# A change to a kernel

A Trainium2 kernel in raw Bass. Each change is traced through the code before it is run; then its result is given, and at the end why.

## The inputs

From the reference program:

~~~python
D_MODEL = 1024
BATCH = 1
SEQ = 1024
DEPTH = 2
HEAD_DIM = 64
N_HEADS_A = 8
N_HEADS_B = 8
W_A = N_HEADS_A * HEAD_DIM
W_B = N_HEADS_B * HEAD_DIM
DILATED_PAIRS = ((128, 1), (512, 4), (2048, 16))
DSW_BLOCK = 64
GRID_W = 64
NA_ROWS = 8
NA_COLS = 16
NA_COL_BLOCK = 16
NA_COL_REGION = NA_COL_BLOCK + NA_COLS
N_HEADS_C = D_MODEL // (2 * HEAD_DIM)
DIFF_BLOCK = 128
D_FF = -(-8 * D_MODEL // (3 * 256)) * 256
RMS_EPS = 1e-6
SUBLN_EPS = 1e-5
kernel_name = "hybrid_dilated_natten_diffattn_encoder"
_drawn_inputs = setup_inputs
def setup_inputs(seed: int = 0) -> dict:
    key = jax.random.key(seed)
    ks = jax.random.split(key, 24)
    f32 = jnp.float32
    def w(k, shape, fan_in):
        return jax.random.normal(k, shape, f32) * fan_in ** -0.5
    def gain(k, n):
        return 1.0 + 0.02 * jax.random.normal(k, (n,), f32)
    D = D_MODEL
    WC = N_HEADS_C * 2 * HEAD_DIM
    return {
        "x": jax.random.normal(ks[0], (BATCH, SEQ, D), f32),
        "a0_norm": gain(ks[1], D),
        "a0_w_in": w(ks[2], (D, 3 * W_A + 3 * W_B), D),
        "a0_w_out": w(ks[3], (W_A + W_B, D), W_A + W_B),
        "a0_rpb": 0.1 * jax.random.normal(ks[4], (N_HEADS_B, 2 * NA_ROWS - 1, 2 * NA_COLS - 1), f32),
        "f0_norm": gain(ks[5], D),
        "f0_w_gate": w(ks[6], (D, D_FF), D),
        "f0_w_up": w(ks[7], (D, D_FF), D),
        "f0_w_down": w(ks[8], (D_FF, D), D_FF),
        "a1_norm": gain(ks[9], D),
        "a1_w_qkv": w(ks[10], (D, 3 * WC), D),
        "a1_w_out": w(ks[11], (WC, D), WC),
        "a1_lam_q1": 0.1 * jax.random.normal(ks[12], (HEAD_DIM,), f32),
        "a1_lam_k1": 0.1 * jax.random.normal(ks[13], (HEAD_DIM,), f32),
        "a1_lam_q2": 0.1 * jax.random.normal(ks[14], (HEAD_DIM,), f32),
        "a1_lam_k2": 0.1 * jax.random.normal(ks[15], (HEAD_DIM,), f32),
        "a1_subln": gain(ks[16], 2 * HEAD_DIM),
        "f1_norm": gain(ks[17], D),
        "f1_w_gate": w(ks[18], (D, D_FF), D),
        "f1_w_up": w(ks[19], (D, D_FF), D),
        "f1_w_down": w(ks[20], (D_FF, D), D_FF),
        "final_norm": gain(ks[21], D),
    }
def setup_inputs(seed=0):
    import zlib
    import numpy as np
    out = dict(_drawn_inputs(seed))
    spreads = {}
    factors = {'a0_norm': 5.161,
     'a0_rpb': 4.173,
     'f0_norm': 2.894,
     'a1_norm': 3.099,
     'a1_lam_q2': 200.0,
     'a1_subln': 26.054,
     'f1_norm': 14.59,
     'final_norm': 20.719}
    for name, (base, spread) in spreads.items():
        noise = np.random.default_rng([zlib.crc32(name.encode()), seed]).standard_normal(out[name].shape)
        drawn = base * np.exp(spread * noise) if base else spread * noise
        out[name] = __import__('jax').numpy.asarray(drawn.astype(out[name].dtype))
    for name, factor in factors.items():
        out[name] = (out[name] * factor).astype(out[name].dtype)
    return out
~~~

## The kernel

This version passes the check below. Parts that the changes do not touch are left out, as marked.

~~~python
import math
import numpy as np
import concourse.bass as bass
from concourse import mybir
D = 1024
T = 1024
KC = D // 128
DH = 64
F = 2816
FT = F // 128
NP = 8
NQ = T // 128
# ... lines 13 to 17 left out
BIAS_W = T + (NQ - 1) * 128
# ... lines 19 to 25 left out
def key_tiles(kind, n):
    if kind != "B":
        return 0, NQ
    lo = max(0, min(2 * n - ROWS // 2, 2 * NQ - ROWS))
    hi = max(0, min(2 * n + 1 - ROWS // 2, 2 * NQ - ROWS)) + ROWS
    return lo // 2, (hi + 1) // 2 - lo // 2
def bias_start(kind, n):
    if kind != "B":
        return 128 * (NQ - 1 - n)
    first = 2 * key_tiles("B", n)[0] - 2 * n
    if key_tiles("B", n)[1] == 5:
        return (EDGE_ROWS + first + 4) * GRID
    return (first + 6) * GRID
def build(nc, x_in, wstrips, wdown, gains, subln, lams, ali_a, ali_c, tab_b, out):
# ... lines 40 to 58 left out
    RT = sb("RT", [128, 2, NQ])
# ... lines 60 to 62 left out
    KS = sb("KS", [128, 2, 2, T], f32r)
    QR = sb("QR", [128, 2, T])
    VS = sb("VS", [128, 2, NQ, 256], f32r)
    BIAS = sb("BIAS", [128, 2, 2, BIAS_W])
    AT = sb("AT", [128, 2, NQ, 2, 256], f32r)
# ... lines 68 to 78 left out
    place[0] = shared
    YL = sb("YL", [128, 2, T])
    YH = sb("YH", [128, KC, T], f32r)
    YO = sb("YO", [128, KC, T], f32r)
    assert place[0] <= nc.sbuf_usable_end
    place[0] = shared
    DR = sb("DR", [128, 1024])
    DS = sb("DS", [128, 2, 1024], f32r)
    SIL = sb("SIL", [128, T])
    UT = sb("UT", [128, T])
    PROD = sb("PROD", [128, T])
    AH = sb("AH", [128, T], f32r)
    AL = sb("AL", [128, T], f32r)
    y_dram = nc.dram_tensor("y_scratch", [KC, 128, T], f32, kind="Internal").ap()
    x_dram = nc.dram_tensor("x_scratch", [128, KC, T], f32, kind="Internal").ap()
    PS = nc.alloc_psum_tensor("PS", [128, 8, 512], f32)
    S_BANK, T_BANK, PV_BANK, FILL_BANK = (0, 2), 4, 6, 7
# ... lines 96 to 101 stand in the diff
        if kind == "C" and n % 2:
            return BIAS[:, 0, 1, 0:w]
        return E0[:, 0:w]
    def f(ap):
        return ap.bitcast(f32)
    S = {}
    for name in ("ones_ready ident_ready gains_full consts_ready lam_ready acc_zero "
                 "raw_full0 raw_full1 w_hi w_lo "
                 "x_full0 x_full1 x_full2 x_full3 x_saved "
                 "sq_done xhi_done xlo_done sadd ssq_done sqrt_done rinv_done spread_done rstd_done "
                 "fill_done fill_evac kmul_done khi_done tv_done vhi_done vlo_done "
                 "xy_act xy_dve bias_full0 bias_full1 bneg_done qk_done ttr_done exp_done rec_done "
                 "p0_ready p1_ready c1_ready escaled t_done hi_done lo_done pv_done y_copy y_done "
                 "y_out0 y_out1 yl_full0 yl_full1 yhi_done ylo_done ysq_done yssq_done ysqrt_done yrec_done yspread_done ynorm_done "
                 "dve_passed pool_passed op_done op_free g_done u_done gmul_done sil_done umul_done prod_done ahi_done alo_done "
                 "d_full d_hi d_lo d_done d_free xy_zero out_ready out_full").split():
        S[name] = nc.alloc_semaphore(name)
    def unit(P, n, m, kind):
        return 8 * P + 2 * (n // 2) + m if kind != "C" else 64 + 4 * (P - 8) + n // 2
    def t_count(P, n, m, kind):
        return 16 * P + 2 * n + m + 1 if kind != "C" else 128 + 8 * (P - 8) + n + 1
    def iterations(eng, body, head, layer):
        if layer == 0:
            with eng.Fori(0, 2) as i:
                head(2 * i, 0, "A")
                body(2 * i, 0, "A", "A", True)
                body(2 * i + 1, 1, "A", "AB", False)
            head(4, 0, "B")
            for P in range(4, 8):
                body(P, P % 2, "B", "B" if P < 7 else None, P < 7)
        else:
            head(8, 0, "C")
            with eng.Fori(0, 3) as i:
                for par in range(2):
                    body(8 + 2 * i + par, par, "C", "C", True)
            body(14, 0, "C", "C", True)
            body(15, 1, "C", None, False)
# ... lines 139 to 149 stand in the diff
    def strip_of(P, layer):
        return 3 * P if layer == 0 else 3 * P + (W_ATTN[1] - 24)
    def sync_program(e):
        def raw(w):
            for x in range(2):
                if not (isinstance(w, int) and w == 0):
                    e.wait_ge(S["w_lo"], 2 * w + x - 1)
                e.dma_start(WR[:, x, :], wstrips[w, x]).then_inc(S[f"raw_full{x}"], 16)
        def load_x(src):
            for c in range(4):
                e.dma_start(X[:, 2 * c:2 * c + 2, :], src[:, 2 * c:2 * c + 2, :]).then_inc(S[f"x_full{c}"], 16)
        def bias(P, par, kind):
            e.wait_ge(S["ttr_done"], 1 + 16 * (P - 1) if not isinstance(P, int) or P else 1)
            if kind == "C":
                e.dma_start(BIAS[:, par, 0, :], ali_c[P - 8]).then_inc(S[f"bias_full{par}"], 16)
            else:
                src, w = (ali_a, BIAS_W) if kind == "A" else (tab_b, TAB_B)
                pair = P if kind == "A" else P - 4
                e.dma_start(BIAS[:, par, :, 0:w], src[pair]).then_inc(S[f"bias_full{par}"], 16)
        def attention(layer):
            P0 = 8 * layer
            kind = "AC"[layer]
            w0 = strip_of(P0, layer)
            raw(w0 + 2)
            e.wait_ge(S["rstd_done"], 2 * layer + 1)
            bias(P0, 0, kind)
            raw(w0 + 3)
            raw(w0 + 4)
            def body(P, par, kind, nxt, looks):
                if nxt is None:
# ... lines 180 to 182 left out
                if nxt != "AB":
                    bias(P + 1, 1 - par, nxt)
                raw(w + 6)
                raw(w + 7)
            if layer == 0:
                with e.Fori(0, 2) as i:
                    for par in range(2):
# ... lines 190 to 193 left out
                        e.dma_start(BIAS[:, 1 - par, :, :], ali_a[P + 1]).then_inc(S[f"bias_full{1 - par}"], 16)
                        raw(w + 6)
                        raw(w + 7)
                for P in range(4, 8):
                    body(P, P % 2, "B", "B" if P < 7 else None, True)
# ... lines 199 to 250 left out
    def pool_program(e):
# ... lines 252 to 258 left out
        def norm1(P, n, kind):
# ... lines 260 to 262 left out
            e.tensor_scalar(E1[:, n % 2, 0:128 * nk], E1[:, n % 2, 0:128 * nk], ST[:, n % 2, 5:6], None,
                            ALU.mult).then_inc(S["p1_ready"], 1)
        def head(P, par, kind):
            norm1(P, 0, kind)
        def body(P, par, kind, nxt, looks):
            for n in range(NQ):
                if n < NQ - 1:
# ... lines 270 to 273 left out
    def act_program(e):
        def w_split(w, slot, used=None):
            if used:
                e.wait_ge(S[used[0]], used[1])
            for x in range(2):
                e.wait_ge(S[f"raw_full{x}"], 16 * w + 16)
                e.activation(WS[:, slot, 0, 512 * x:512 * x + 512], WR[:, x, :], ACT.Copy).then_inc(S["w_hi"], 1)
        def prep_chunk(N, j, b):
# ... lines 282 to 284 left out
            if N < 4:
                e.activation(HH[:, j, :], X[:, j, :], ACT.Copy, scale=GAIN[:, N, bass.ds(j, 1)]).then_inc(S["xhi_done"], 1)
        def root(N):
            e.wait_ge(S["ssq_done"], N + 1)
            e.activation(RT[:, 0, :], PS[:, SSQ_BANK, 0:NQ], ACT.Sqrt, scale=1.0 / D,
                         bias=EPS[:, 0:1]).then_inc(S["sqrt_done"], 1)
        def rstd(N):
            e.wait_ge(S["spread_done"], N + 1)
            e.activation(RSTD[:, :], banks(SSQ_BANK, 2), ACT.Copy).then_inc(S["rstd_done"], 1)
        def xy(P, par, n):
            e.wait_ge(S["fill_evac"], 6 * P + (5 if n < 4 else 6))
            e.wait_ge(S["qk_done"], 1 + 16 * P + 2 * n)
            q = QR[:, par, 128 * n:128 * n + 128]
            e.activation(XY[0:64, 0, :], q[0:64], ACT.Copy).then_inc(S["xy_act"], 1)
            e.activation(XY[64:128, 1, :], q[64:128], ACT.Copy).then_inc(S["xy_act"], 1)
        def exp(P, n, m, kind):
            k0, nk = key_tiles(kind, n)
            e.wait_ge(S["ttr_done"], 1 + 16 * P + 2 * n + m + 1)
            t = e_tile(kind, n, m, 128 * nk)
            e.activation(t, t, ACT.Exp, scale=-1.0, bias=ST[:, n % 2, m:m + 1],
                         accum_out=ST[:, n % 2, 2 + m:3 + m]).then_inc(S["exp_done"], 1)
# ... lines 306 to 316 stand in the diff
                dst = VS[:, par, 4 * vv:4 * vv + 4, 0:128]
                src = PS[:, PV_BANK, :].rearrange("p (k d) -> p k d", k=4)
            else:
                dst = VS[:, par, 4 * vv:4 * vv + 4, :].rearrange("p k (m s d) -> p k m s d", m=2, s=2)[:, :, :, 0, :]
                src = PS[:, PV_BANK, :].rearrange("p (k m d) -> p k m d", k=4, m=2)
            e.activation(dst, src, ACT.Copy).then_inc(S["vhi_done"], 1)
        def hi(P, n, m, kind):
            k0, nk = key_tiles(kind, n)
            b = m if kind != "C" else (n // 2) % 2
            e.wait_ge(S["t_done"], t_count(P, n, m, kind))
            e.wait_ge(S["pv_done"], unit(P, n, m, kind) + 1)
            c = 128 * (n % 2)
            e.activation(AT[:, b, k0:k0 + nk, 0, c:c + 128],
                         banks(T_BANK, 2)[:, 0:128 * nk].rearrange("p (k q) -> p k q", k=nk),
                         ACT.Copy).then_inc(S["hi_done"], 1)
        def y_copy(P, n, m, kind):
            u = unit(P, n, m, kind)
            e.wait_ge(S["pv_done"], u + 3)
            e.wait_ge(S[f"y_out{m}"], 1 + 64 * P + 16 * (n // 2))
            e.activation(YS[0:64, m, :], PS[64:128, PV_BANK, 0:256], ACT.Copy).then_inc(S["y_copy"], 1)
        def y_dma(P, n, m, kind):
            e.wait_ge(S["y_done"], 1 + unit(P, n, m, kind) + 1)
            c = 256 * (n // 2)
            if kind == "C":
                b = (n // 2) % 2
                e.dma_start(y_dram[P - 8, :, c:c + 256], YS[:, b, :]).then_inc(S[f"y_out{b}"], 16)
            else:
                e.dma_start(y_dram[P, 64 * m:64 * m + 64, c:c + 256], YS[0:64, m, :]).then_inc(S[f"y_out{m}"], 16)
        def attention(layer):
            P0, kind = 8 * layer, "AC"[layer]
            w0 = strip_of(P0, layer)
            w_split(w0 + 1, 1, ("u_done", FT * layer) if layer else None)
# ... lines 349 to 357 stand in the diff
                exp(P, 0, 0, kind)
                xy(P, par, 1)
                exp(P, 0, 1, kind)
                if kind == "C":
                    escale(P, 0)
            def body(P, par, kind, nxt, looks):
                w = strip_of(P, layer)
# ... lines 365 to 378 stand in the diff
                        xy(P + 1, 1 - par, n - 6)
                    if kind == "C":
                        if go:
                            escale(Pn, nn)
                        hi(P, n, 0, kind)
                    else:
# ... lines 385 to 401 stand in the diff
            if k >= 2:
                e.wait_ge(S["yssq_done"], k - 1)
            e.activation(SQ[:, k % 2, :], YL[:, k % 2, :], ACT.Square).then_inc(S["ysq_done"], 1)
        def out_projection(o):
            for k in range(KC):
                b = k % 2
                if o == 0:
                    e.wait_ge(S[f"yl_full{b}"], 16 * (k // 2 + 1))
                    e.activation(YH[:, k, :], YL[:, b, :], ACT.Copy).then_inc(S["yhi_done"], 1)
                else:
                    if k == 0:
                        y_square(0)
                    e.wait_ge(S["yssq_done"], k + 1)
                    if k >= 2:
                        e.wait_ge(S["yspread_done"], k - 1)
                    e.activation(RT[:, b, :], PS[:, SSQ_BANK + b, 0:NQ], ACT.Sqrt, scale=1.0 / 128,
                                 bias=EPS[:, 1:2]).then_inc(S["ysqrt_done"], 1)
# ... lines 419 to 421 left out
                    e.activation(YH[:, k, :], YL[:, b, :], ACT.Copy).then_inc(S["yhi_done"], 1)
            N = 2 * o + 1
# ... lines 424 to 431 left out
        def ffn(n):
            def body(t, first=False, last=False, final=False):
                TT = FT * n + t
                if not first:
                    e.wait_ge(S["d_full"], 16 * TT)
                    e.wait_ge(S["d_done"], 1 + 16 * (TT - 1))
                    e.activation(DS[:, 0, :], DR[:, :], ACT.Copy).then_inc(S["d_hi"], 1)
                    e.wait_ge(S["prod_done"], TT)
                    e.activation(AH[:, :], PROD[:, :], ACT.Copy).then_inc(S["ahi_done"], 1)
# ... lines 441 to 453 left out
            N = 2 * n + 2
# ... lines 455 to 476 left out
    def dve_program(e):
        def w_split(w, slot):
            for x in range(2):
                e.wait_ge(S["w_hi"], 2 * w + x + 1)
                c = 512 * x
                e.tensor_tensor(WS[:, slot, 1, c:c + 512], WR[:, x, :], f(WS[:, slot, 0, c:c + 512]),
                                ALU.subtract).then_inc(S["w_lo"], 1)
# ... lines 484 to 487 left out
        def prep_chunk(N, j, b):
# ... lines 489 to 493 left out
            if N < 4:
                e.wait_ge(S["xhi_done"], 8 * N + j + 1)
                e.scalar_tensor_tensor(out=HL[:, j, :], in0=X[:, j, :], scalar=GAIN[:, N, bass.ds(j, 1)],
                                       in1=f(HH[:, j, :]), op0=ALU.mult, op1=ALU.subtract).then_inc(S["xlo_done"], 1)
        def root(N):
            e.wait_ge(S["sqrt_done"], N + 1)
            e.reciprocal(RT[:, 0, :], RT[:, 0, :]).then_inc(S["rinv_done"], 1)
        def evac(P, par, k, layer, bank=FILL_BANK):
            e.wait_ge(S["fill_done"], 6 * P + k + 1)
            half = k % 2
            c = 512 * half
            ps = PS[:, bank, :]
            r = RSTD[:, c:c + 512]
            if k < 2:
                e.tensor_tensor(QR[:, par, c:c + 512], ps, r, ALU.mult).then_inc(S["fill_evac"], 1)
            elif k >= 4:
                e.wait_ge(S["tv_done"], 2 * P + 2)
# ... lines 511 to 520 stand in the diff
            if kind == "C":
                v = VS[:, par, 4 * vv:4 * vv + 4, :]
                dst, high = v[:, :, 128:256], v[:, :, 0:128]
                src = PS[:, PV_BANK, :].rearrange("p (k d) -> p k d", k=4)
            else:
                v = VS[:, par, 4 * vv:4 * vv + 4, :].rearrange("p k (m s d) -> p k m s d", m=2, s=2)
                dst, high = v[:, :, :, 1, :], v[:, :, :, 0, :]
                src = PS[:, PV_BANK, :].rearrange("p (k m d) -> p k m d", k=4, m=2)
            e.tensor_tensor(dst, src, f(high), ALU.subtract).then_inc(S["vlo_done"], 1)
        def xy(P, par, n):
            e.wait_ge(S["fill_evac"], 6 * P + (5 if n < 4 else 6))
            e.wait_ge(S["qk_done"], 1 + 16 * P + 2 * n)
            q = QR[:, par, 128 * n:128 * n + 128]
            e.tensor_copy(XY[64:128, 0, :], q[0:64])
            e.tensor_copy(XY[0:64, 1, :], q[64:128])
            e.wait_ge(S["xy_act"], 16 * P + 2 * n + 2)
            e.tensor_tensor(XY[0:64, 2, :], q[0:64], f(XY[0:64, 0, :]), ALU.subtract)
            e.tensor_tensor(XY[64:128, 3, :], q[64:128], f(XY[64:128, 1, :]), ALU.subtract).then_inc(S["xy_dve"], 1)
        def ttr(P, par, n, m, kind):
# ... lines 540 to 544 left out
            e.tensor_tensor_reduce(out=t, in0=banks(S_BANK[m], 2)[:, 0:128 * nk],
                                   in1=BIAS[:, par, m if kind != "C" else 0, c:c + 128 * nk],
# ... lines 547 to 551 left out
        def norm0(P, n, kind):
            k0, nk = key_tiles(kind, n)
            e.wait_ge(S["rec_done"], 16 * P + 2 * n + 1)
            e.tensor_scalar(E0[:, 0:128 * nk], E0[:, 0:128 * nk], ST[:, n % 2, 4:5], None,
                            ALU.mult).then_inc(S["p0_ready"], 1)
        def factors(P, n):
# ... lines 558 to 560 left out
            e.tensor_tensor(ST[:, n % 2, 6:7], ST[:, n % 2, 5:6], NEGLAM[:, 2:3], ALU.mult).then_inc(S["c1_ready"], 1)
        def combine(P, n):
            e.wait_ge(S["escaled"], 8 * P + n + 1 - 64)
            e.scalar_tensor_tensor(out=e_tile("C", n, 0), in0=e_tile("C", n, 0), scalar=ST[:, n % 2, 4:5], in1=E1[:, n % 2, :],
                                   op0=ALU.mult, op1=ALU.add).then_inc(S["p0_ready"], 1)
        def lo(P, n, m, kind):
            k0, nk = key_tiles(kind, n)
            b = m if kind != "C" else (n // 2) % 2
            e.wait_ge(S["hi_done"], t_count(P, n, m, kind))
            c = 128 * (n % 2)
            e.tensor_tensor(AT[:, b, k0:k0 + nk, 1, c:c + 128],
                            banks(T_BANK, 2)[:, 0:128 * nk].rearrange("p (k q) -> p k q", k=nk),
                            f(AT[:, b, k0:k0 + nk, 0, c:c + 128]), ALU.subtract).then_inc(S["lo_done"], 1)
        def y_add(P, n, m, kind):
            if kind == "C":
                b = (n // 2) % 2
                e.wait_ge(S["pv_done"], unit(P, n, m, kind) + 3)
                e.wait_ge(S[f"y_out{b}"], 1 + 16 * (32 + 2 * (P - 8) + n // 4))
                e.tensor_copy(YS[:, b, :], PS[:, PV_BANK, 0:256]).then_inc(S["y_done"], 1)
            else:
                e.wait_ge(S["y_copy"], unit(P, n, m, kind) + 1)
                e.tensor_tensor(YS[0:64, m, :], PS[0:64, PV_BANK, 0:256], YS[0:64, m, :],
                                ALU.add).then_inc(S["y_done"], 1)
        def bias_ready(P, par, kind):
            e.wait_ge(S[f"bias_full{par}"], 8 * P - 8 * par + 16)
        def negate(P, par):
            bias_ready(P, par, "B")
            for m in range(2):
                e.tensor_scalar(BIAS[:, par, m, 0:TAB_B], BIAS[:, par, m, 0:TAB_B], -1.0, None,
                                ALU.mult).then_inc(S["bneg_done"], 1)
        def attention(layer):
            P0, kind = 8 * layer, "AC"[layer]
            w0 = strip_of(P0, layer)
# ... lines 594 to 599 left out
            evac(P0, 0, 0, layer, FIRST_BANKS[0])
            w_split(w0 + 2, 0)
            evac(P0, 0, 1, layer, FIRST_BANKS[1])
            vlo(P0, 0, 0, kind)
            evac(P0, 0, 2, layer, FIRST_BANKS[2])
            vlo(P0, 0, 1, kind)
            evac(P0, 0, 3, layer, FIRST_BANKS[3])
            evac(P0, 0, 4, layer, FIRST_BANKS[4])
            w_split(w0 + 3, 1)
            evac(P0, 0, 5, layer, FIRST_BANKS[5])
            def start(P, par, kind):
                bias_ready(P, par, kind)
                if kind == "B":
                    negate(P, par)
                    e.wait_ge(S["bneg_done"], 2 * (P - 4) + 2)
                xy(P, par, 0)
                ttr(P, par, 0, 0, kind)
                ttr(P, par, 0, 1, kind)
                xy(P, par, 1)
                if kind == "C":
                    factors(P, 0)
                    combine(P, 0)
                else:
                    recip(P, 0, 0)
                    norm0(P, 0, kind)
                    recip(P, 0, 1)
            def body(P, par, kind, nxt, looks):
                w = strip_of(P, layer)
# ... lines 628 to 635 stand in the diff
                            if kind == "B":
                                e.wait_ge(S["bneg_done"], 2 * (P + 1 - 4) + 2)
                        ttr(Pn, parn, nn, 0, kind)
                    if kind == "C" and go:
                        ttr(Pn, parn, nn, 1, kind)
                    if kind != "C":
                        lo(P, n, 0, kind)
                        if go:
# ... lines 644 to 651 stand in the diff
                        xy(P + 1, 1 - par, n - 6)
# ... lines 653 to 677 stand in the diff
                b = k % 2
                if o == 1:
                    e.wait_ge(S["ysqrt_done"], k + 1)
                    e.reciprocal(RT[:, b, :], RT[:, b, :]).then_inc(S["yrec_done"], 1)
                    e.wait_ge(S["yspread_done"], k + 1)
                    e.scalar_tensor_tensor(out=YL[:, b, :], in0=YL[:, b, :], scalar=SUBG[:, 1:2], in1=banks(2 * b, 2),
                                           op0=ALU.mult, op1=ALU.mult).then_inc(S["ynorm_done"], 1)
                e.wait_ge(S["yhi_done"], 8 * o + k + 1)
                e.tensor_tensor(YO[:, k, :], YL[:, b, :], f(YH[:, k, :]), ALU.subtract).then_inc(S["ylo_done"], 1)
            N = 2 * o + 1
            zero_acc(N)
            for c in range(4):
                e.wait_ge(S[f"x_full{c}"], 16 * (o + 2))
            with e.Fori(0, KC // 2) as i:
                for b in range(2):
                    j = 2 * i + b
                    w_split(W_OUT[o] + j + 1, (b + 1) % 2)
                    for h in range(2):
                        e.wait_ge(S["op_done"], 1 + 16 * o + 2 * j + h + 1)
                        xs = X[:, j, 512 * h:512 * h + 512]
                        e.tensor_tensor(xs, PS[:, 2 * b + h, :], xs, ALU.add).then_inc(S["op_free"], 1)
                    prep_chunk(N, j, b)
            root(N)
        def ffn(n):
            def body(t, first=False, last=False, final=False):
                TT = FT * n + t
                if not first:
                    e.wait_ge(S["u_done"], TT)
                    e.tensor_tensor(UT[:, :], banks(U_BANK, 2), RSTD[:, :], ALU.mult).then_inc(S["umul_done"], 1)
                    e.wait_ge(S["d_hi"], TT)
                    e.tensor_tensor(DS[:, 1, :], DR[:, :], f(DS[:, 0, :]), ALU.subtract).then_inc(S["d_lo"], 1)
                    e.wait_ge(S["sil_done"], TT)
                    e.wait_ge(S["umul_done"], TT)
                    e.tensor_tensor(PROD[:, :], SIL[:, :], UT[:, :], ALU.mult).then_inc(S["prod_done"], 1)
                    e.wait_ge(S["ahi_done"], TT)
                    e.tensor_tensor(AL[:, :], PROD[:, :], f(AH[:, :]), ALU.subtract).then_inc(S["alo_done"], 1)
                if not last:
                    w_split(W_FFN[n] + 2 * t + 1, 1)
                for ev in range(16):
                    if not first:
                        e.wait_ge(S["d_done"], 1 + 16 * (TT - 1) + ev + 1)
                        xs = X[:, ev // 2, 512 * (ev % 2):512 * (ev % 2) + 512]
                        e.tensor_tensor(xs, PS[:, D_BANK + ev % 4, :], xs, ALU.add).then_inc(S["d_free"], 1)
                    if ev == 5 and not last:
# ... lines 722 to 725 left out
                        e.tensor_tensor(g, g, RSTD[:, :], ALU.mult).then_inc(S["gmul_done"], 1)
# ... lines 727 to 733 left out
            N = 2 * n + 2
# ... lines 735 to 740 left out
        e.tensor_tensor(LP[:, 0, :], LV[:, 0, :], LV[:, 1, :], ALU.mult).then_inc(S["consts_ready"], 1)
        e.tensor_tensor(LP[:, 1, :], LV[:, 2, :], LV[:, 3, :], ALU.mult).then_inc(S["consts_ready"], 1)
# ... lines 743 to 745 left out
        e.tensor_scalar(SUBG[:, 1:2], SUBG[:, 0:1], 1.0 - LAM_INIT, None, ALU.mult).then_inc(S["consts_ready"], 1)
        e.wait_ge(S["lam_ready"], 3)
        e.tensor_tensor(NEGLAM[:, 3:4], NEGLAM[:, 1:2], NEGLAM[:, 0:1], ALU.subtract).then_inc(S["consts_ready"], 1)
# ... lines 749 to 765 left out
        for k in range(KC):
            e.scalar_tensor_tensor(out=X[:, k, :], in0=X[:, k, :], scalar=GAIN[:, 4, k:k + 1], in1=RSTD[:, :],
                                   op0=ALU.mult, op1=ALU.mult).then_inc(S["out_ready"], 1)
    def pe_program(e):
        def three(ps, wh, wl, xh, xl, start, stop):
            e.matmul(ps, wh, xh, start=start, stop=False)
            e.matmul(ps, wh, xl, start=False, stop=False)
            return e.matmul(ps, wl, xh, start=False, stop=stop)
        def sums(src, bank, done):
            for t in range(NQ):
                last = e.matmul(PS[:, bank, t:t + 1], src[:, 128 * t:128 * t + 128], ONES[:, 0:1],
                                start=True, stop=True)
            last.then_inc(S[done], 1)
        def spread(col, bank, done):
            for t in range(NQ):
                last = e.matmul(PS[:, bank + t // 4, 128 * (t % 4):128 * (t % 4) + 128],
                                col[:, t:t + 1].to_broadcast([128, 128]), IDENT[:, :], start=True, stop=True)
            last.then_inc(S[done], 1)
        def ssq(N):
            e.wait_ge(S["sadd"], 8 * N + 8)
            e.wait_ge(S["ones_ready"], 1)
            sums(ACC, SSQ_BANK, "ssq_done")
        def spread_rstd(N):
            e.wait_ge(S["rinv_done"], N + 1)
            spread(RT[:, 0, :], SSQ_BANK, "spread_done")
        def fill(P, k, a, b, layer, prep=None, bank=None):
            w = strip_of(P, layer) + k // 2
# ... lines 793 to 799 stand in the diff
                if h == 0 and g in (0, 12):
                    e.wait_ge(S["w_lo"], 2 * w + 1 + g // 12)
                if prep is not None and part == 0:
                    e.wait_ge(S["xlo_done"], 8 * prep + c + 1)
                wt = WS[:, slot, 1 if part == 2 else 0, 128 * c:128 * c + 128]
                xt = (HL if part == 1 else HH)[:, c, 512 * h:512 * h + 512]
                last = e.matmul(ps, wt, xt, start=g == 0, stop=g == 23)
            if b == 24:
                last.then_inc(S["fill_done"], 1)
        fill_par = [0]
        def tv(P, par, vv, kind):
            e.wait_ge(S["fill_evac"], 6 * P + vv + 1)
            for k in range(4):
                c = 512 * vv + 128 * k
                last = e.transpose(PS[:, PV_BANK, 128 * k:128 * k + 128], QR[:, par, c:c + 128], IDENT[:, :])
            last.then_inc(S["tv_done"], 1)
        def qk(P, par, n, kind, fresh=False):
            k0, nk = key_tiles(kind, n)
            e.wait_ge(S["xy_dve"], 8 * P + n + 1)
            for m in range(2):
                e.wait_ge(S["ttr_done"], 1 + 16 * P + (0 if fresh else 2 * n + m - 1))
                for c in range(0, nk, 4):
                    wd = 128 * min(4, nk - c)
                    k = 128 * (k0 + c)
                    ps = PS[:, S_BANK[m] + c // 4, 0:wd]
                    e.matmul(ps, XY[:, m, :], KS[:, par, m, k:k + wd], start=True, stop=False)
                    last = e.matmul(ps, XY[:, 2 + m, :], KS[:, par, m, k:k + wd], start=False, stop=True)
                last.then_inc(S["qk_done"], 1)
        def turn(P, n, m, kind):
# ... lines 829 to 832 left out
            for k in range(nk):
                last = e.transpose(PS[:, T_BANK + k // 4, 128 * (k % 4):128 * (k % 4) + 128],
                                   src[:, 128 * k:128 * k + 128], IDENT[:, :])
            last.then_inc(S["t_done"], 1)
        def pv(P, par, n, m, kind):
            b = m if kind != "C" else (n // 2) % 2
            u = unit(P, n, m, kind)
            e.wait_ge(S["lo_done"], 1 + t_count(P, n, m, kind))
            e.wait_ge(S["y_done"], 1 + u)
            e.wait_ge(S["vlo_done"], 2 * P + 2)
            a0, na = key_tiles(kind, n - 1)
            b0, nb = key_tiles(kind, n)
            both = list(range(max(a0, b0), min(a0 + na, b0 + nb)))
            tiles = [(k, 0, 256) for k in both]
            tiles += [(k, 0, 128) for k in range(a0, a0 + na) if k not in both]
            tiles += [(k, 128, 256) for k in range(b0, b0 + nb) if k not in both]
            todo = []
            for k, lo_, hi_ in tiles:
                if kind == "C":
                    passes = [(0, 0), (0, 1), (128, 0)]
                    todo += [(VS[:, par, k, v:v + 128], AT[:, b, k, p, lo_:hi_], lo_, hi_) for v, p in passes]
                else:
                    v = VS[:, par, k, 128 * m:128 * m + 128]
                    todo += [(v, AT[:, b, k, p, lo_:hi_], lo_, hi_) for p in range(2)]
            for i, (v, p, lo_, hi_) in enumerate(todo):
                last = e.matmul(PS[:, PV_BANK, lo_:hi_], v, p, start=i == 0, stop=i == len(todo) - 1)
            last.then_inc(S["pv_done"], 1)
        def attention(layer):
            P0, kind, N = 8 * layer, "AC"[layer], 2 * layer
            fill_par[0] = 0
            if layer:
                e.wait_ge(S["d_free"], 4 + 16 * FT)
            def first(k, prep=None):
                fill(P0, k, 0, 24, layer, prep=prep, bank=FIRST_BANKS[k])
            first(0, prep=N)
            ssq(N)
            first(1)
            spread_rstd(N)
            first(2)
            tv(P0, 0, 0, kind)
            first(3)
            e.wait_ge(S["vlo_done"], 2 * P0 + 1)
            tv(P0, 0, 1, kind)
            first(4)
            e.wait_ge(S["fill_evac"], 6 * P0 + 1)
            first(5)
            def start(P, par, kind):
                qk(P, par, 0, kind, fresh=True)
# ... lines 881 to 887 stand in the diff
                        qk(P, par, n + 1, kind)
                    elif looks:
                        qk(P + 1, 1 - par, 0, kind)
                    if part[0]:
                        fill(P + 1, *part[0], layer)
# ... lines 893 to 911 stand in the diff
                for k in range(KC + 1):
                    if k < KC:
                        e.wait_ge(S["ysq_done"], k + 1)
                        if k >= 2:
                            e.wait_ge(S["ysqrt_done"], k - 1)
                        sums(SQ[:, k % 2, :], SSQ_BANK + k % 2, "yssq_done")
                    if k:
                        e.wait_ge(S["yrec_done"], k)
                        if k >= 3:
                            e.wait_ge(S["ynorm_done"], k - 2)
                        spread(RT[:, (k - 1) % 2, :], 2 * ((k - 1) % 2), "yspread_done")
                e.wait_ge(S["ynorm_done"], KC)
            with e.Fori(0, KC // 2) as i:
                for b in range(2):
                    j = 2 * i + b
                    w = W_OUT[o] + j
                    for h in range(2):
                        ps = PS[:, 2 * b + h, :]
                        e.wait_ge(S["op_free"], 16 * o + 2 * j + h + 1)
                        for k in range(KC):
# ... lines 932 to 935 left out
                            last = three(ps, WS[:, b, 0, 128 * k:128 * k + 128], WS[:, b, 1, 128 * k:128 * k + 128],
# ... lines 937 to 939 left out
        def ffn(n):
            N = 2 * n + 1
            def body(t, first=False, last=False):
# ... lines 943 to 947 left out
                for step in range(16):
                    if not last:
                        gate, h, c0 = step < 8, (step // 4) % 2, 2 * (step % 4)
                        slot = 0 if gate else 1
                        ps = PS[:, (G_BANK if gate else U_BANK) + h, :]
# ... lines 953 to 960 left out
                        for c in (c0, c0 + 1):
# ... lines 962 to 965 left out
                            mm = three(ps, WS[:, slot, 0, 128 * c:128 * c + 128], WS[:, slot, 1, 128 * c:128 * c + 128],
# ... lines 967 to 970 left out
                    if not first and step >= 4:
                        until = 16 if step == 15 else (step - 3) * 16 // 12
                        while e_next < until:
# ... lines 974 to 980 left out
                            mm = three(PS[:, D_BANK + ev % 4, :], DS[:, 0, 128 * j:128 * j + 128],
# ... lines 982 to 1017 left out
def tables():
    p = np.arange(128)[:, None]
    d = np.abs(np.arange(BIAS_W)[None, :] - 128 * (NQ - 1) - p)
# ... lines 1021 to 1028 left out
    par, col = np.divmod(np.arange(128), GRID)
# ... lines 1030 to 1086 left out
~~~

## The check

Each version is built for the chip and then run in the instruction-level simulator with its race detector on. The run must end, and the outputs must be finite and agree with the reference within bounds. A version can fail by a data race, a semaphore race, a deadlock, NaN or inf, wrong values, a read of memory that it has not written, or a refusal by the build. The simulator fills memory that was never written with NaN and refuses most reads of bytes that still belong to an earlier tile.

## Change 1, to the kernel above

~~~diff
--- before.py
+++ after.py
@@ -96,6 +96,8 @@
     G_BANK, U_BANK, D_BANK, SSQ_BANK = 0, 2, 4, 4
     def banks(a, n, w=512):
         return PS[:, a:a + n, 0:w].rearrange("p a b -> p (a b)")
+    def k_full(layer, bank):
+        return PS[:, bank, :] if layer == 0 else BIAS[:, 1, 1, 0:512]
     def e_tile(kind, n, m, w=T):
         if m:
             return E1[:, n % 2, 0:w]
@@ -139,11 +141,17 @@
     def thirds(k, a, b):
         c = (b - a) // 3
         return [(k, a, a + c), (k, a + c, a + 2 * c), (k, a + 2 * c, b)]
-    FILLS = [thirds(0, 0, 24), thirds(1, 0, 12), [(1, 12, 24), None, (2, 0, 12)], thirds(2, 12, 24),
-             thirds(3, 0, 24), thirds(4, 0, 12), [(4, 12, 24), None, (5, 0, 12)], thirds(5, 12, 24)]
-    EVAC_START = {1: 0, 4: 2, 5: 3}
-    EVAC_MID = {2: 1, 6: 4}
-    TV_AT = {2: 0, 4: 1}
+    FILLS_AB = [thirds(0, 0, 24), thirds(1, 0, 12), [(1, 12, 24), None, (2, 0, 12)], thirds(2, 12, 24),
+                thirds(3, 0, 24), thirds(4, 0, 12), [(4, 12, 24), None, (5, 0, 12)], thirds(5, 12, 24)]
+    FILLS_C = [thirds(0, 0, 24), thirds(1, 0, 24), thirds(2, 0, 12), [(2, 12, 24), None, (3, 0, 8)],
+               thirds(3, 8, 24), thirds(4, 0, 20), [(4, 20, 24), None, (5, 0, 6)], thirds(5, 6, 24)]
+    FILLS = {"A": FILLS_AB, "B": FILLS_AB, "C": FILLS_C}
+    EVAC_START_AB, EVAC_START_C = {1: 0, 4: 2, 5: 3}, {1: 0, 2: 1, 5: 3}
+    EVAC_MID_AB, EVAC_MID_C = {2: 1, 6: 4}, {3: 2, 6: 4}
+    EVAC_START = {"A": EVAC_START_AB, "B": EVAC_START_AB, "C": EVAC_START_C}
+    EVAC_MID = {"A": EVAC_MID_AB, "B": EVAC_MID_AB, "C": EVAC_MID_C}
+    TV_AT_AB, TV_AT_C = {2: 0, 4: 1}, {3: 0, 5: 1}
+    TV_AT = {"A": TV_AT_AB, "B": TV_AT_AB, "C": TV_AT_C}
     SPLIT_AT = {0: 4, 3: 5, 6: 6}
     SPLIT_USED = {0: 6, 3: 8, 6: 10}
     FIRST_BANKS = [7, 3, 2, 1, 0, 7]
@@ -306,11 +314,12 @@
         def escale(P, n):
             e.wait_ge(S["c1_ready"], 8 * P + n + 1 - 64)
             e.activation(E1[:, n % 2, :], E1[:, n % 2, :], ACT.Copy, scale=ST[:, n % 2, 6:7]).then_inc(S["escaled"], 1)
-        def khi(P, par, kk, bank=FILL_BANK):
+        def khi(P, par, kk, layer, bank=FILL_BANK):
             e.wait_ge(S["kmul_done"], 2 * P + kk + 1)
             c = 512 * kk
-            e.activation(KS[0:64, par, 0, c:c + 512], PS[0:64, bank, :], ACT.Copy).then_inc(S["khi_done"], 1)
-            e.activation(KS[64:128, par, 1, c:c + 512], PS[64:128, bank, :], ACT.Copy).then_inc(S["khi_done"], 1)
+            full = k_full(layer, bank)
+            e.activation(KS[0:64, par, 0, c:c + 512], full[0:64], ACT.Copy).then_inc(S["khi_done"], 1)
+            e.activation(KS[64:128, par, 1, c:c + 512], full[64:128], ACT.Copy).then_inc(S["khi_done"], 1)
         def vhi(P, par, vv, kind):
             e.wait_ge(S["tv_done"], 2 * P + vv + 1)
             if kind == "C":
@@ -349,9 +358,9 @@
             rstd(2 * layer)
             w_split(w0 + 2, 0, ("fill_done", 6 * P0 + 2))
             vhi(P0, 0, 0, kind)
-            khi(P0, 0, 0, FIRST_BANKS[2])
+            khi(P0, 0, 0, layer, FIRST_BANKS[2])
             vhi(P0, 0, 1, kind)
-            khi(P0, 0, 1, FIRST_BANKS[3])
+            khi(P0, 0, 1, layer, FIRST_BANKS[3])
             w_split(w0 + 3, 1, ("fill_done", 6 * P0 + 4))
             def start(P, par, kind):
                 xy(P, par, 0)
@@ -365,14 +374,16 @@
                 for n in range(NQ):
                     go = n < NQ - 1 or looks
                     Pn, nn = (P, n + 1) if n < NQ - 1 else (P + 1, 0)
-                    if nxt and EVAC_START.get(n) in (2, 3):
-                        khi(P + 1, 1 - par, EVAC_START[n] - 2)
+                    if nxt and EVAC_START[kind].get(n) in (2, 3):
+                        khi(P + 1, 1 - par, EVAC_START[kind][n] - 2, layer)
                     if kind != "C":
                         hi(P, n, 0, kind)
                     if go:
                         exp(Pn, nn, 0, kind)
                     if kind == "C" and go:
                         exp(Pn, nn, 1, kind)
+                    if nxt and EVAC_MID[kind].get(n) in (2, 3):
+                        khi(P + 1, 1 - par, EVAC_MID[kind][n] - 2, layer)
                     if n < NQ - 2:
                         xy(P, par, n + 2)
                     elif looks:
@@ -385,17 +396,20 @@
                         hi(P, n, 1, kind)
                         if go:
                             exp(Pn, nn, 1, kind)
-                    if nxt and n in TV_AT:
-                        vhi(P + 1, 1 - par, TV_AT[n], kind)
+                    if nxt and n in TV_AT[kind]:
+                        vhi(P + 1, 1 - par, TV_AT[kind][n], kind)
                     if n % 2 and kind != "C":
                         y_copy(P, n, 0, kind)
                     if nxt and n in SPLIT_AT:
                         w_split(w + SPLIT_AT[n], (par + SPLIT_AT[n]) % 2, ("fill_done", 6 * P + SPLIT_USED[n]))
-                    if n % 2:
-                        if kind != "C":
-                            y_copy(P, n, 1, kind)
-                            y_dma(P, n, 0, kind)
-                        y_dma(P, n, 1 if kind != "C" else 0, kind)
+                    if n % 2 and kind != "C":
+                        y_copy(P, n, 1, kind)
+                        y_dma(P, n, 0, kind)
+                        y_dma(P, n, 1, kind)
+                    if kind == "C" and n in (2, 4, 6):
+                        y_dma(P, n - 1, 0, kind)
+                if kind == "C":
+                    y_dma(P, NQ - 1, 0, kind)
             iterations(e, body, start, layer)
         def y_square(k):
             e.wait_ge(S[f"yl_full{k % 2}"], 16 * (4 + k // 2 + 1))
@@ -511,10 +525,11 @@
                 e.scalar_tensor_tensor(out=QR[:, par, c:c + 512], in0=ps, scalar=-DH ** -0.5, in1=r,
                                        op0=ALU.mult, op1=ALU.mult).then_inc(S["fill_evac"], 1)
             else:
-                e.tensor_tensor(ps, ps, r, ALU.mult).then_inc(S["kmul_done"], 1)
+                full = k_full(layer, bank)
+                e.tensor_tensor(full, ps, r, ALU.mult).then_inc(S["kmul_done"], 1)
                 e.wait_ge(S["khi_done"], 4 * P + 2 * half + 2)
-                e.tensor_tensor(KS[64:128, par, 0, c:c + 512], ps[0:64], f(KS[0:64, par, 0, c:c + 512]), ALU.subtract)
-                e.tensor_tensor(KS[0:64, par, 1, c:c + 512], ps[64:128], f(KS[64:128, par, 1, c:c + 512]),
+                e.tensor_tensor(KS[64:128, par, 0, c:c + 512], full[0:64], f(KS[0:64, par, 0, c:c + 512]), ALU.subtract)
+                e.tensor_tensor(KS[0:64, par, 1, c:c + 512], full[64:128], f(KS[64:128, par, 1, c:c + 512]),
                                 ALU.subtract).then_inc(S["fill_evac"], 1)
         def vlo(P, par, vv, kind):
             e.wait_ge(S["vhi_done"], 2 * P + vv + 1)
@@ -628,8 +643,8 @@
                 for n in range(NQ):
                     go = n < NQ - 1 or looks
                     Pn, nn, parn = (P, n + 1, par) if n < NQ - 1 else (P + 1, 0, 1 - par)
-                    if nxt and n in EVAC_START:
-                        evac(P + 1, 1 - par, EVAC_START[n], layer)
+                    if nxt and n in EVAC_START[kind]:
+                        evac(P + 1, 1 - par, EVAC_START[kind][n], layer)
                     if go:
                         if n == NQ - 1:
                             bias_ready(P + 1, 1 - par, kind)
@@ -644,8 +659,8 @@
                             recip(Pn, nn, 0)
                             norm0(Pn, nn, kind)
                             ttr(Pn, parn, nn, 1, kind)
-                    if nxt and n in EVAC_MID:
-                        evac(P + 1, 1 - par, EVAC_MID[n], layer)
+                    if nxt and n in EVAC_MID[kind]:
+                        evac(P + 1, 1 - par, EVAC_MID[kind][n], layer)
                     if n < NQ - 2:
                         xy(P, par, n + 2)
                     elif looks:
@@ -653,25 +668,28 @@
                     if kind == "C":
                         if go:
                             factors(Pn, nn)
+                            combine(Pn, nn)
                         lo(P, n, 0, kind)
                     else:
                         lo(P, n, 1, kind)
                         if go:
                             recip(Pn, nn, 1)
-                    if nxt and n in TV_AT:
-                        vlo(P + 1, 1 - par, TV_AT[n], kind)
-                    if kind == "C" and go:
-                        combine(Pn, nn)
+                    if nxt and n in TV_AT[kind]:
+                        vlo(P + 1, 1 - par, TV_AT[kind][n], kind)
                     if nxt == "B" and n == 3:
                         negate(P + 1, 1 - par)
-                    if n % 2:
+                    if n % 2 and kind != "C":
                         y_add(P, n, 0, kind)
+                    if kind == "C" and n in (2, 4, 6):
+                        y_add(P, n - 1, 0, kind)
                     if nxt and n in SPLIT_AT:
                         w_split(w + SPLIT_AT[n], (par + SPLIT_AT[n]) % 2)
                     if n % 2 and kind != "C":
                         y_add(P, n, 1, kind)
                 if nxt:
                     evac(P + 1, 1 - par, 5, layer)
+                if kind == "C":
+                    y_add(P, NQ - 1, 0, kind)
             iterations(e, body, start, layer)
         def out_projection(o):
             for k in range(KC):
@@ -793,7 +811,10 @@
             h = k % 2
             slot = (fill_par[0] + k // 2) % 2
             if a == 0 and bank is None:
-                e.wait_ge(S["fill_evac"], 6 * P + k)
+                if layer and k in (3, 4):
+                    e.wait_ge(S["kmul_done"], 2 * P + k - 2)
+                else:
+                    e.wait_ge(S["fill_evac"], 6 * P + k)
             ps = PS[:, FILL_BANK if bank is None else bank, :]
             for g in range(a, b):
                 c, part = g // 3, g % 3
@@ -881,7 +902,7 @@
             def body(P, par, kind, nxt, looks):
                 fill_par[0] = 1 - par
                 for n in range(NQ):
-                    part = FILLS[n] if nxt else [None] * 3
+                    part = FILLS[kind][n] if nxt else [None] * 3
                     if kind != "C":
                         turn(P, n, 0, kind)
                     if n < NQ - 1:
@@ -893,19 +914,23 @@
                     turn(P, n, 1 if kind != "C" else 0, kind)
                     if part[1]:
                         fill(P + 1, *part[1], layer)
-                    if nxt and n in TV_AT:
+                    if nxt and n in TV_AT[kind]:
                         e.wait_ge(S["y_done"], 1 + unit(P, n, 0, kind))
-                        tv(P + 1, 1 - par, TV_AT[n], kind)
+                        tv(P + 1, 1 - par, TV_AT[kind][n], kind)
                     if n % 2 and kind != "C":
-                        if nxt and n - 1 in TV_AT:
-                            e.wait_ge(S["vlo_done"], 2 * (P + 1) + TV_AT[n - 1] + 1)
+                        if nxt and n - 1 in TV_AT[kind]:
+                            e.wait_ge(S["vlo_done"], 2 * (P + 1) + TV_AT[kind][n - 1] + 1)
                         pv(P, par, n, 0, kind)
+                    if kind == "C" and n in (2, 4, 6):
+                        if nxt and n - 1 in TV_AT[kind]:
+                            e.wait_ge(S["vlo_done"], 2 * (P + 1) + TV_AT[kind][n - 1] + 1)
+                        pv(P, par, n - 1, 0, kind)
                     if part[2]:
                         fill(P + 1, *part[2], layer)
-                    if n % 2:
-                        if kind == "C" and nxt and n - 1 in TV_AT:
-                            e.wait_ge(S["vlo_done"], 2 * (P + 1) + TV_AT[n - 1] + 1)
-                        pv(P, par, n, 1 if kind != "C" else 0, kind)
+                    if n % 2 and kind != "C":
+                        pv(P, par, n, 1, kind)
+                if kind == "C":
+                    pv(P, par, NQ - 1, 0, kind)
             iterations(e, body, start, layer)
         def out_projection(o):
             if o == 1:
~~~

### Trace

1. The diff hunk by hunk.
 - `k_full(layer, bank)`: a PSUM bank for layer 0, `BIAS[:, 1, 1, 0:512]` for layer 1.
 - `FILLS`, `EVAC_START`, `EVAC_MID` and `TV_AT` become dicts by kind, with new C tables.
 - `khi` takes `layer` and reads `full`, both in the prologue and in the body. The ACT body gains a MID call of `khi`.
 - ACT `y_dma` for C runs at n=2,4,6 on n-1, plus once after the loop.
 - DVE `evac` writes scaled K to `full` and subtracts from it.
 - DVE body: `combine` moves ahead of `lo`, `y_add` for C is delayed, and the last one follows `evac(...5)`.
 - PE `fill`: in layer 1 the wait for k=3,4 is on `kmul_done`.
 - PE body: `pv` for C is delayed by one n, and the last one follows the loop.

2. Do `FILLS_C` groups cover 0..24 once? k=0 and k=1 take 0-8, 8-16, 16-24 at n=0 and n=1. k=2 takes 0-4, 4-8, 8-12, then 12-24 at n=3. k=3 takes 0-8 at n=3, then `thirds(3, 8, 24)` with c=5: 8-13, 13-18, 18-24. k=4 takes 0-6, 6-12, 12-20, then 20-24 at n=6. k=5 takes 0-6, then 6-12, 12-18, 18-24. Each starts at g=0 once, ends at b=24 once, and g=12 is executed inside a part, so its `w_lo` wait is met.

3. Weights. With w=`strip_of(P, layer)`, the split of w+5 at n=3 waits for `fill_done` 6P+8, meaning k=1 of the next pair, which PE ends at n=1. The split of w+6 at n=6 waits for 6P+10, k=3, ended at n=4. The split at n=0 waits for 6P+6, k=5, ended at the previous n=7. k=4 starts at n=5, after the n=3 split, and k=2 starts at n=2, after the n=0 split. Slots are overwritten only after their fills end.

4. Evacuation against fills, with P'=P+1. DVE order is evac 0 (n=1), 1 (n=2 start), 2 (n=3 mid), 3 (n=5 start), 4 (n=6 mid), 5 (after the loop), so the counts stay in k order. PE k=2 at n=2 waits for `fill_evac` 6P'+2. DVE gives it at the start of n=2, needing only fill 1 from PE n=1.

5. Bank 7 reuse under the new wait. k=3 waits for `kmul_done` ≥ 2P'+1 and k=4 for 2P'+2. `kmul_done` is raised by `e.tensor_tensor(full, ps, r, ALU.mult)`, in layer 1 the only reader of `ps`, since `khi` and both subtractions read `full`. The increment sits on the reading instruction itself, so PE overwrites a bank already consumed. k=5 waits for `fill_evac` 6P'+5, which follows evac 4. Can the older value meet it? Each earlier pair adds exactly two `kmul_done`, so no.

6. Cycle hunt at n=3. PE: qk(4), fill (2,12,24), turn(3), tv(0), then fill (3,0,8) waiting for `kmul_done`. DVE: both ttr of tile 4 (qk(4) is issued), then evac 2 on fill 2, then `khi_done`. ACT: both exp of tile 4, then the MID `khi(..., 0)`. The ttr have been done before evac 2, so ACT reaches `khi`; xy(5) follows on both engines in the same order. No cycle.
 At n=5: ACT does `khi(1)` first, and DVE evac 3 first, on fill 3 ended at PE n=4. PE fill k=4 waits for its multiply only.
 At n=6: evac 4 waits for fill 4, PE's part[0], and `tv_done` 2P'+2 from n=5. xy(P',0) then needs `fill_evac` 6P'+5, just produced, and qk(7) issued earlier.

7. The scratch `BIAS[:, 1, 1, 0:512]`: who else owns it in layer 1? C loads only `BIAS[:, par, 0, :]`. The odd E tile is `BIAS[:, 0, 1, 0:w]`, other bytes. The C ttr reads index 0. Its last layer-0 reader is ttr of pair 7, m=1, on DVE, long before. The write comes first (evac 2), then ACT reads after `kmul_done`, then DVE reads after `khi_done`, which implies the multiply completed, so the same-engine read-after-write is semaphored. Evac 3 rewrites after ACT's reads (`khi_done` waited) and after DVE's own earlier reads in the strict FIFO.

8. Aliases through `place[0] = shared`. Where `shared` is taken is in left-out lines. If it is at KS, BIAS[1,1] begins at 40960+23040=64000 bytes. The FFN set ends at 32768. YO spans 40960 to 73728 and does overlap. YO is read by PE in out_projection(0), before the layer-1 fills whose `fill_done` evac waits for. YO is next written by DVE in out_projection(1), after DVE's own reads and after the awaited ACT reads. This closes as far as the printed lines show.

9. Operand rules. `KS[64:128] <- full[0:64], KS[0:64]`: both SBUF inputs start at partition 0. The other has both at 64. The Trainium skill's VectorE page warns of two SBUF inputs in different quadrants; neither instruction is such a one. The multiply has one PSUM and one SBUF input. BIAS is f32, the outputs go to f32r KS as before, and `khi` is a plain SBUF copy on ACT.

10. PV bank sequence in C, U=unit of n=0. PE: pv(1) at n=2, tv(0) at n=3, pv(3) at n=4, tv(1) at n=5, pv(5) at n=6, pv(7) after the loop. tv(0) waits for `y_done` 1+U+1, raised by y_add(1) at DVE n=2. pv(3) waits for `vlo_done` 2P'+1 through `n - 1 in TV_AT[kind]` (3). tv(1) waits for 1+U+2, from y_add(3) at n=4. pv(5) waits for 2P'+2 and pv(7) for y_add(5), n=6. Every handover of the bank has a wait, including against the ACT read in `vhi`, which `vlo` follows.

11. AT buffers with pv delayed. At n=2 hi writes b=1 while pv(1) reads b=0. hi(4) waits for `pv_done` ≥ U+3, the value after unit U by y_add's `unit + 3`. PE gives it at n=2. The next pair's hi(0) needs only pv(5); pv(7) reads b=1. hi(P',2) writes b=1 and waits for pv(7). Could this block? PE issues pv(7) before the next body.

12. Delayed y. DVE n=2: lo(2), then y_add(1), whose pv(1) PE issues after turn(2), with lo(1) already done. ACT y_dma(1) comes last at n=2. The YS free counts keep n//4 of the actual tile (0,0,1,1). After the loop: PE has ended fill 5, then pv(7); DVE evac 5, then y_add(7); ACT y_dma(7). No one waits backwards. Pair 15 takes the same tail without evac.

13. `combine` before `lo`. It waits for `escaled`, and ACT already issues `escale(Pn, nn)` ahead of `hi(P, n)`. escale needs only `factors`, directly before combine. The old order needed hi before combine; the new one needs less. The tile written is the n+1 parity, already owned by exp(n+1). The ttr and turn waits are partly left out, and their count order is untouched.

14. tv source and Q. QR V halves are written at n=1 and n=2, read by tv at n=3 and n=5, and overwritten by evac 4 and 5 only after `tv_done` 2P'+2. VS[1-par] was last read by the previous pair's pv(7), before tv(0) on the PE queue, and vhi waits for `tv_done`. KS[1-par] was last read by the previous pair's qk(7), ahead of the fills.

15. Weighing. No fault came out of the schedule, the counts or the operands. The riskiest new access is PE's early refill of bank 7 together with the scratch in BIAS. It is closed by `kmul_done` on the sole PSUM reader and by `e.wait_ge(S["khi_done"], 4 * P + 2 * half + 2)`. Residual doubt lies in the unprinted aliasing and turn/ttr waits. The forecast is that the version passes.

Verdict before the run: it passes the check (chance of passing: 86 in 100).

### Result

The version failed with a data race.

~~~text
RaceCondition: Single-core race (core 0)
WRITE(BIAS_66) without proper synchronization with prior op READ(BIAS_66) which is DVE instruction #1712, but this WRITE is only synchronized with DVE instructions through #1711.
Prior Instruction I-5858 : DVE TensorTensor wait:S[khi_done]>=34 out=[dt.float32r@KS_63_set+262144:[[4096, 64], [1, 512]]] in=[dt.float32@BIAS_66_set+5760:[[7680, 64], [1, 512]], dt.float32@KS_63_set:[[4096, 64], [1, 512]]] op=AluOpType.subtract 
Current Instruction I-5863 : DVE TensorTensor wait:S[fill_done]>=52 out=[dt.float32@BIAS_66_set+5760:[[7680, 128], [1, 512]]] in=[dt.float32@PS_set+512:[[4096, 128], [1, 512]], dt.float32@RSTD_51_set+512:[[1024, 128], [1, 512]]] op=AluOpType.mult  update:S[kmul_done]++1
~~~

## Trying a fix

The prior instruction's `khi_done` >= 34 is `4 * P + 2 * half + 2` for P=8, half 0: the first subtraction of evac k=2, reading `full[0:64]`. The current instruction's `fill_done` >= 52 is `6 * P + k + 1` for P=8, k=3: the next multiply, writing the same scratch at offset 5760. The DVE has waited only as far as #1711, while the read is #1712. Queue order on DVE is not taken as completion, so step 7's FIFO argument fails. `full = k_full(layer, bank)` set this off by giving both halves one buffer. In the body, the new `kmul_done` wait in `fill` also lets fill 3 start without either subtraction. The multiply needs `fill_evac` >= 6P+k, raised by the last subtraction. Restoring that wait in `fill` would miss the prologue and undo the early refill, so it belongs in `evac`.

~~~diff
--- before.py
+++ after.py
@@ -527,4 +527,6 @@
             else:
                 full = k_full(layer, bank)
+                if layer:
+                    e.wait_ge(S["fill_evac"], 6 * P + k)
                 e.tensor_tensor(full, ps, r, ALU.mult).then_inc(S["kmul_done"], 1)
                 e.wait_ge(S["khi_done"], 4 * P + 2 * half + 2)
~~~

For P=8, k=3 the wait is 51, raised by the second subtraction of evac 2, behind the first on the same queue. All six evacs of a pair increment `fill_evac` once in k order, so 6P+k is always issued earlier on DVE and cannot deadlock. For k=2 it also covers the previous pair's scratch reads. PE's early refill stays. The remaining risk is a second race in the reordered C schedule or in left-out waits, which this early stop hid. Chance of passing: 83 in 100.

The patched version passed the check.

The pass confirms that order from the k=2 subtractions to the k=3 multiply was missing and that no further fault stops this version; the patched version was not run on a chip. The patch cures the fault and keeps the early refill of bank 7. Its wait at k=2 was not tested apart. A second half of `BIAS[:, 1, 1, :]` for the odd K half would be another place to mend, untried.

## Why change 1 failed

The rule comes from the message: queue order on DVE does not order a write after an earlier read; a wait or an explicit drain must. In the prologue, only the second subtraction and `vlo` stand between that read and the next multiply. `vhi_done` does not depend on the read, and `first(3)` on PE waits for no `fill_evac`.

Before the change the prologue scaled each K half in its own bank of `FIRST_BANKS`, bank 2 and then bank 1, so no scaled K was overwritten there.

On a chip harm looks unlikely: the VectorE queue is strict FIFO and other DVE operations intervene. The same-engine hazard that the Trainium skill's VectorE page reports as measured is a read after a write.

The trace in hindsight. Step 7 went wrong. It saw the pair and closed it with "after DVE's own earlier reads in the strict FIFO", taking issue order for completion order, although the same step asked for a semaphore on the read-after-write. It also traced no prologue, where `evac(P0, 0, 2, ...)`, `vlo(P0, 0, 1, kind)` and `evac(P0, 0, 3, ...)` follow one another.

Step 5 treated `kmul_done` on the sole PSUM reader as enough. It is, for bank 7. But in the loop body the replaced `fill_evac` wait had also carried the subtractions' completion through PE to the next multiply, and that second duty was not examined. There the printed waits supply the order instead: `xy(P, par, 5)` follows evac 2 on DVE and raises `xy_dve`, `qk` of tile 5 waits for it, and `xy(P, par, 6)` on DVE waits for that `qk_done` before evac 3.

Step 15 named the `khi_done` wait as one of the two that close the scratch and the refill. It covers ACT's reads and the multiply before them, and that multiply's `kmul_done` covers nothing after the multiply. The patched version adds a wait that covers the subtractions' reads, in `evac`, which serves prologue and body alike.

To carry over. When separate banks are replaced by one scratch buffer, follow a semaphore from its last reader to its next writer, even on the same VectorE queue, and do so in the prologue as well as the loop. When a wait is weakened, list every access it ordered.
